# A change to a kernel

A Trainium2 kernel in raw Bass for eight cores. Each change is traced through the code before it is run; then its result is given, and at the end why.

## The inputs

From the reference program:

~~~python
D_MODEL = 1024
BATCH = 1
SEQ = 1024
DEPTH = 1
CHUNK = 64
Q_BLOCK = 128
MEM_LEN = 256
POOL_WIDTH = D_MODEL
POOL_WINDOWS = (2, 4, 8, 16)
POOL_GROUPS = len(POOL_WINDOWS)
POOL_GROUP_DIM = POOL_WIDTH // POOL_GROUPS
DIFF_HEADS = 8
DIFF_HEAD_DIM = 64
DIFF_WIDTH = DIFF_HEADS * 2 * DIFF_HEAD_DIM
LAMBDA_INIT_BASE = 0.8
LAMBDA_INIT_AMP = 0.6
LAMBDA_INIT_RATE = 0.3
REL_BUCKETS = 32
REL_MAX_DIST = 128
CROSS_HEADS = 4
CROSS_HEAD_DIM = D_MODEL // CROSS_HEADS
D_FF = 4 * D_MODEL
IN_WIDTH = POOL_WIDTH + 3 * DIFF_WIDTH
EPS = 1e-6
NEG_INF = -1e30
kernel_name = "hybrid_pool_diffattn_gated_encoder"
_drawn_inputs = setup_inputs
def setup_inputs(seed: int = 0) -> dict:
    key = jax.random.key(seed)
    ks = jax.random.split(key, 32)
    f32 = jnp.float32
    def nrm(k, shape, fan_in):
        return jax.random.normal(k, shape, f32) * (fan_in ** -0.5)
    def gain(k, shape):
        return 1.0 + 0.05 * jax.random.normal(k, shape, f32)
    L = DEPTH
    return {
        "x": jax.random.normal(ks[0], (BATCH, SEQ, D_MODEL), f32),
        "mem": jax.random.normal(ks[1], (BATCH, MEM_LEN, D_MODEL), f32),
        "norm_mix_g": gain(ks[2], (L, D_MODEL)),
        "w_in": nrm(ks[3], (L, D_MODEL, IN_WIDTH), D_MODEL),
        "w_pool_group": nrm(ks[4], (L, POOL_GROUPS, POOL_GROUP_DIM, POOL_GROUP_DIM), POOL_GROUP_DIM),
        "pool_scale": gain(ks[5], (L, POOL_WIDTH)),
        "w_a_proj": nrm(ks[6], (L, POOL_WIDTH, D_MODEL), POOL_WIDTH),
        "lambda_q1": 0.1 * jax.random.normal(ks[7], (L, DIFF_HEAD_DIM), f32),
        "lambda_k1": 0.1 * jax.random.normal(ks[8], (L, DIFF_HEAD_DIM), f32),
        "lambda_q2": 0.1 * jax.random.normal(ks[9], (L, DIFF_HEAD_DIM), f32),
        "lambda_k2": 0.1 * jax.random.normal(ks[10], (L, DIFF_HEAD_DIM), f32),
        "subln_g": gain(ks[11], (L, 2 * DIFF_HEAD_DIM)),
        "rel_bias": 0.1 * jax.random.normal(ks[12], (REL_BUCKETS, DIFF_HEADS), f32),
        "w_b_proj": nrm(ks[13], (L, DIFF_WIDTH, D_MODEL), DIFF_WIDTH),
        "w_gate": nrm(ks[14], (L, D_MODEL, 2 * D_MODEL), D_MODEL),
        "b_gate": 0.01 * jax.random.normal(ks[15], (L, 2 * D_MODEL), f32),
        "w_out": nrm(ks[16], (L, D_MODEL, D_MODEL), D_MODEL),
        "norm_cross_g": gain(ks[17], (L, D_MODEL)),
        "norm_mem_g": gain(ks[18], (L, D_MODEL)),
        "w_cq": nrm(ks[19], (L, D_MODEL, D_MODEL), D_MODEL),
        "w_ckv": nrm(ks[20], (L, D_MODEL, 2 * D_MODEL), D_MODEL),
        "w_co": nrm(ks[21], (L, D_MODEL, D_MODEL), D_MODEL),
        "norm_mlp_g": gain(ks[22], (L, D_MODEL)),
        "w_ff1": nrm(ks[23], (L, D_MODEL, D_FF), D_MODEL),
        "w_ff2": nrm(ks[24], (L, D_FF, D_MODEL), D_FF),
        "final_norm_g": gain(ks[25], (D_MODEL,)),
    }
def setup_inputs(seed=0):
    import zlib
    import numpy as np
    out = dict(_drawn_inputs(seed))
    spreads = {}
    factors = {'lambda_k1': 200.0,
     'lambda_q2': 8.0,
     'lambda_k2': 8.0,
     'subln_g': 2.698,
     'b_gate': 8.0,
     'norm_cross_g': 8.0,
     'norm_mem_g': 8.0,
     'lambda_q1': 64.0,
     'norm_mlp_g': 6.488}
    for name, (base, spread) in spreads.items():
        noise = np.random.default_rng([zlib.crc32(name.encode()), seed]).standard_normal(out[name].shape)
        drawn = base * np.exp(spread * noise) if base else spread * noise
        out[name] = __import__('jax').numpy.asarray(drawn.astype(out[name].dtype))
    for name, factor in factors.items():
        out[name] = (out[name] * factor).astype(out[name].dtype)
    return out
~~~

## The kernel

This version passes the check below. Parts that the changes do not touch are left out, as marked.

~~~python
from contextlib import ExitStack
import numpy as np
import concourse.bass as bass
import concourse.mybir as mybir
F32 = mybir.dt.float32
F32R = mybir.dt.float32r
ALU = mybir.AluOpType
ACT = mybir.ActivationFunctionType
AX = mybir.AxisListType
CORES = 8
P = 128
S = 1024
D = 1024
KT = D // P
ST = S // P
HALF = 512
HEADS = 8
DH = 64
# ... lines 19 to 30 left out
KB = 1024
SPLIT_AHEAD = {"u cols": 4, "mixed": 4, "h cross": 4, "co": 3, "h mlp": 3, "cv": 6, "cross scores": 4, "cross probs": 4,
               "up": 3, "down": 4}
V_MIX, V_CROSS, V_MEM, V_MLP, V_POOL, V_SUB = 0, KT, 2 * KT, 3 * KT, 4 * KT, 5 * KT
# ... lines 35 to 43 left out
DONE = {}
# ... lines 45 to 48 left out
BANK = {}
# ... lines 50 to 63 left out
def _place(what, bank=None, high=False):
    if bank is None:
        bank = _turn[0] % 4
        _turn[0] += 1
    BANK[what] = (bank, _fills[bank], _highs[bank])
    _fills[bank] += 1
    _highs[bank] += high
def _step(*step, units=()):
    PLAN.append(step)
    DONE[step] = len(PLAN)
# ... lines 74 to 76 left out
def _transposes(*what, bank=None, high=True):
    if bank is None:
        bank = 6 + _turn[1] % 2
        _turn[1] += 1
    _place(what, bank, high)
    _step(*what)
def _schedule():
# ... lines 84 to 125 left out
    def ck_steps(c, lo=0, hi=2, banks=(None, None)):
        if lo == 0:
            for d in range(2):
                _place(("ck", c, d), banks[d], high=True)
        for j in range(lo, hi):
            _step("ck", c, j, units=[FIRST[("ck", c)] + j])
    def linear(*job, lo=0, hi=4):
        for j in range(lo, hi):
# ... lines 134 to 140 stand in the diff
        _step("v", pair, j, units=[FIRST[("v", pair)], FIRST[("v", pair)] + 1])
    def gate_steps(part):
        if part % 2 == 0:
            _place(("gate", part // 2), 2)
# ... lines 145 to 149 left out
    def sum_squares(half):
        _place(("x squares", half), 5 - half)
        _step("x squares", half)
    def rstd_rows(half):
        _place(("x rows", half), 5)
# ... lines 155 to 160 left out
    for r in range(3):
        _transposes("own", r, bank=(6, 7, 4)[r])
# ... lines 163 to 170 left out
    for i in range(2):
        _place(("q", i), i)
    linear("q", 0, hi=2)
    for i in range(4):
# ... lines 175 to 181 stand in the diff
        _place(("scores", h, 0), 4)
        _step("scores", h, 0)
        if last:
# ... lines 185 to 187 left out
        _place(("scores", h, 1), 4)
        _step("scores", h, 1)
# ... lines 190 to 194 left out
        for i in range(2):
            _transposes("probs", h, i, high=False)
# ... lines 197 to 200 left out
        _place(("attend", h), 1 if last else 3)
        _step("attend", h)
        if last:
            ck_steps(1, lo=1)
# ... lines 205 to 211 stand in the diff
    _turn[0] = 0
    def u_steps(i):
        _place(("u", i))
# ... lines 215 to 217 left out
    def two(name, after={}, banks=(None, None)):
        for i in range(2):
            _place((name, i), banks[i])
# ... lines 221 to 295 left out
        before, slot, step = min(slots, key=lambda s: s[:2])
# ... lines 297 to 300 left out
HIGH_ACT = FIRST["ck", 1]
HIGH_AHEAD = 2
# ... lines 303 to 319 left out
       for slot, before, step in _slots(RAW_POOLS)]
LOADS = [sum(RAW[v][0] == RAW[u][0] for v in range(u + 1)) for u in range(len(UNITS))]
SPLIT = [(slot, LAST_READ[before] if before >= 0 else step) for slot, before, step in _slots(SPLIT_POOLS)]
def build(nc, t, out):
    ctx = ExitStack()
    with ctx:
        origin = (nc.sbuf_base + 63) // 64 * 64
        def at(name, shape, offset, dt=F32):
            n = 4
            for s in shape[1:]:
                n *= s
            assert origin + offset + n <= nc.sbuf_top, name
            return nc.alloc_sbuf_tensor_at(name, shape, dt, offset=origin + offset)
# ... lines 333 to 345 stand in the diff
        XDIAG = [XT[i][:, KT - 1, :] for i in range(2)]
        XSQ = at("own_squared", [P, D], 112 * KB)
# ... lines 348 to 379 left out
        def keep(name, shape, dt=F32):
            nonlocal o
            offset_of[name] = o
            n = 4
            for s in shape[1:]:
                n *= s
            tensor = at(name, shape, o, dt)
            o += (n + 31) // 32 * 32
            return tensor
        H = keep("residual", [P, D])
        XRSTD = at("x_rstd", [P, S], offset_of["residual"])
# ... lines 391 to 402 left out
        GATE = keep("gates", [P, 2 * D])
        O = keep("attn_out", [P, HEADS, P])
        COLS = keep("columns", [P, P + NVEC + 1])
        IDN = COLS[:, 0:P]
        CC = COLS[:, P:P + NVEC]
        HON = COLS[0:HALO, P + NVEC:]
        GSUB = keep("subln", [P, 1])
        SS = keep("sum_squares", [P, NSTAT])
        VAR = keep("variance", [P, NSTAT])
        SQR = keep("root", [P, NSTAT])
# ... lines 413 to 418 stand in the diff
        SCL = keep("out_factor", [P, HEADS])
        CMX = keep("cross_max", [P, CHEADS])
        CNM = keep("cross_neg_max", [P, CHEADS])
        CLS = keep("cross_sums", [P, CHEADS])
        CRL = keep("cross_recips", [P, CHEADS])
# ... lines 424 to 430 stand in the diff
                WR.append(at(f"w_raw_{len(WR)}", [P, KT * P], start + i * slot_bytes))
        TABLE = at("bias_table", [32, BL + HEADS], shared)
# ... lines 433 to 440 left out
        banks = [ctx.enter_context(nc.psum_tensor(f"bank{b}", [P, HALF], F32)) for b in range(4)]
        SC = ctx.enter_context(nc.psum_tensor("score_banks", [P, 2 * HALF], F32))
        TP = ctx.enter_context(nc.psum_tensor("transpose_banks", [P, 2 * HALF], F32))
        PS = [b[:, :] for b in banks] + [SC[:, 0:HALF], SC[:, HALF:], TP[:, 0:HALF], TP[:, HALF:]]
        def sem(name):
            return ctx.enter_context(nc.semaphore(name))
# ... lines 447 to 458 left out
        x_squared = sem("x_squared")
        x_summed = sem("x_summed")
# ... lines 461 to 467 stand in the diff
        mask_loaded = sem("mask_loaded")
        mask_set = sem("mask_set")
# ... lines 470 to 475 stand in the diff
        mem_t_loaded = sem("mem_t_loaded")
        mem_hi = sem("mem_hi")
# ... lines 478 to 515 left out
        def in_sbuf(*what):
            bank, n, _ = BANK[what]
            return bank_free[bank], n + 1
        def tiles(ap):
            return ap.rearrange("p (k c) -> p k c", c=P)
        def high_taken(*what):
            bank, _, n = BANK[what]
            return bank_hi[bank], n + 1
# ... lines 524 to 528 left out
        def mem_low(engine, waits, i):
            ks = slice(4 * i, 4 * i + 4)
            waits.wait_ge(mem_hi, i + 1)
            engine.tensor_tensor(MNL[:, ks, :], MT[:, ks, :], MNH[:, ks, :].bitcast(F32),
                                 ALU.subtract).then_inc(mem_lo[i], 1)
        def pooled_low(engine, waits, g):
            waits.wait_ge(pooled_hi, g + 1)
            engine.tensor_tensor(PLL[:, g], PL[:, g], PLH[:, g].bitcast(F32), ALU.subtract).then_inc(pooled_lo[g], 1)
        @block.sync
        def _(sp):
            def load_units(lo, hi):
                for u in range(lo, hi):
# ... lines 541 to 544 left out
                    if after:
                        kind, n = after
                        if kind == "unit":
                            sp.wait_ge(w_lo, n + 1)
                        else:
                            sp.wait_ge(tensor_done, n)
# ... lines 551 to 558 left out
            sp.dma_start(TABLE[:], t["bias_table"]).then_inc(table_loaded, 16)
            load_x(0)
            load_units(1, 3)
            sp.dma_start(XS[:], t["x_own"][0:P, :]).then_inc(own_loaded, 16)
            sp.dma_start(XHALO[:], t["x_own"][P:XW, :]).then_inc(own_loaded, 16)
            load_x(1)
            sp.dma_start(ROWS[:], t["rows"].partition_broadcast(P)).then_inc(rows_loaded, 16)
            load_units(3, 4)
            for i in range(3):
                sp.wait_ge(*in_sbuf("bias rows", i))
            sp.dma_start(row_scratch, BR[:]).then_inc(bias_stored, 16)
            sp.wait_ge(tensor_done, DONE["own", 2])
            sp.dma_start(MASK[:], t["front_mask"].partition_broadcast(P)).then_inc(mask_loaded, 16)
            sp.wait_ge(bias_stored, 16)
            def load_bias(h):
                if h:
                    sp.wait_ge(*in_sbuf("scores", h - 1, 1))
                src = row_scratch[h:h + 1, 0:1]
                sp.dma_start(BT[:], bass.AP(src.tensor, src.offset, [[1, P], [1, S]])).then_inc(bias_loaded, 16)
            def store_pooled(n):
                half, g = divmod(n, GROUPS)
                sp.wait_ge(pooled, n + 1)
                c = slice((2 * g + half) * HALF, (2 * g + half + 1) * HALF)
                sp.dma_start(pooled_scratch[:, c], PB[:, n % 2, :]).then_inc(pooled_stored[n % 2], 16)
            load_bias(0)
            load_units(4, 7)
            sp.wait_ge(x_lo, KT + KT // 2)
            sp.wait_ge(x_summed, KT - 1 + KT // 2 - 1)
            for i in range(2):
                sp.dma_start(MN[:, i, :], t["mem"][0, i * P:(i + 1) * P, :]).then_inc(mem_loaded, 16)
# ... lines 589 to 597 left out
            for i in range(4):
                sp.wait_ge(*in_sbuf("mem", i))
            sp.dma_start(mem_scratch, MTS[:].rearrange("p k m -> p (k m)")).then_inc(mem_stored, 16)
            sp.wait_ge(mem_stored, 16)
            sp.dma_start(GATE[:], t["b_gate"][0].partition_broadcast(P)).then_inc(gate_bias_loaded, 16)
            for h in range(1, HEADS):
# ... lines 604 to 606 left out
                if h == HEADS - 1:
                    load_units(loaded, loaded + 2)
                    loaded += 2
                    sp.wait_ge(tensor_done, DONE["k", h, 0, 1])
                    sp.dma_start(MT[:].rearrange("p k m -> p (k m)"), mem_scratch).then_inc(mem_t_loaded, 16)
                    load_units(loaded, loaded + 2)
                    loaded += 2
                    for i in range(2):
# ... lines 615 to 621 stand in the diff
            sp.dma_start(FG[:], t["final_norm_g"].partition_broadcast(P)).then_inc(final_gain_loaded, 16)
            load_units(FIRST["out", 0], len(UNITS))
            for i in range(2):
                sp.wait_ge(out_ready, i + 1)
                c = slice(i * HALF, (i + 1) * HALF)
                sp.dma_start(out[:, c], NAT[1][:, c]).then_inc(out_stored, 16)
            sp.wait_ge(out_stored, 32)
        @block.gpsimd
        def _(pool):
            def high_parts(lo, hi):
                for u in range(lo, hi):
# ... lines 633 to 636 left out
                    nc.gpsimd.tensor_scalar(WH[slot][:], WR[RAW[u][0]][:], 1.0, 1.0, ALU.mult,
                                            ALU.mult).then_inc(w_hi, 1)
            def mask_bias(h):
                pool.wait_ge(bias_loaded, 16 * (h + 1))
                nc.gpsimd.tensor_tensor(BT[:], BT[:], MASK[:], ALU.add).then_inc(bias_ready, 1)
            def windows(lo, hi):
                for n in range(lo, hi):
# ... lines 644 to 652 left out
                    nc.gpsimd.tensor_tensor(dst[:, :, 0:width], src[:, :, 0:width], src[:, :, w:w + width],
                                            ALU.add).then_inc(window, 1)
            def sum_squares(half, lo, hi):
                sums = XRSTD[:, half * HALF:(half + 1) * HALF]
                for k in range(lo, hi):
                    pool.wait_ge(x_squared, KT * half + k + 1)
                    done = (KT - 1) * half + k - 1
                    if k > 1:
                        pool.wait_ge(x_summed, done)
                    nc.gpsimd.tensor_tensor(sums, XTSQ[0][:, 0, :] if k == 1 else sums,
                                            XTSQ[k // 4][:, k % 4, :], ALU.add).then_inc(x_summed, 1)
# ... lines 664 to 669 left out
            pool.wait_ge(x_summed, 2 * (KT - 1))
            nc.gpsimd.memset(MASK[P // 2:P, S - DH:S], NEG * DH ** 0.5).then_inc(mask_set, 1)
# ... lines 672 to 684 left out
        def _(pe):
            mm = nc.tensor.matmul
            def fill(what):
                bank, n, _ = BANK[what]
                if n:
                    pe.wait_ge(bank_free[bank], n)
                return PS[bank]
            def wait_taken(*what):
                pe.wait_ge(*in_sbuf(*what))
# ... lines 694 to 728 left out
            def v_job(pair, j):
                acc = fill(("v", pair, j))
                u = FIRST["v", pair]
                for i in range(2):
                    half, tile = divmod(2 * j + i, 4)
                    c = slice(tile * P, (tile + 1) * P)
                    for k in range(KT):
                        if k % 4 == 0:
                            wh, wl = unit(u + k // 4)
# ... lines 738 to 752 stand in the diff
                columns(("probs", h, i), PM[:, 0, :], i)
            def attend(h):
                acc = fill(("attend", h))
# ... lines 756 to 758 left out
                for i in range(ST):
                    if i % 4 == 0:
                        wait_taken("probs", h, i // 4)
                    ins = mm(acc[:, 0:P], AT[:, i, :], VS[:, 2 * i + h % 2, :], start=(i == 0), stop=(i == ST - 1))
                ins.then_inc(tensor_done, 1)
            def ck_job(c, lo=0, hi=2):
                accs = [fill(("ck", c, d)) if lo == 0 else PS[BANK["ck", c, d][0]] for d in range(2)]
# ... lines 766 to 806 left out
            def sum_squares(half):
                acc = fill(("x squares", half))
                pe.wait_ge(x_summed, (KT - 1) * (half + 1))
# ... lines 810 to 813 left out
            def rstd_rows(half):
                acc = fill(("x rows", half))
                pe.wait_ge(x_diagonals, half + 1)
                mm(acc, ONES[:], XDIAG[half], start=True, stop=True).then_inc(tensor_done, 1)
# ... lines 818 to 971 left out
            for i in range(2):
                wait_taken("cross scores", i)
# ... lines 974 to 1001 left out
        def _(act):
            A = nc.scalar.activation
            high = HIGH_ACT
            def high_for(*step, ahead=None):
                nonlocal high
                needed = NEEDS[DONE[step] - 1]
                if ahead is None:
                    ahead = SPLIT_AHEAD.get(step[0], 2) + HIGH_AHEAD
                while high < min(len(UNITS), needed + ahead):
# ... lines 1011 to 1013 left out
                    act.wait_ge(w_loaded[RAW[high][0]], 16 * LOADS[high])
                    if after:
                        act.wait_ge(tensor_done, after)
                    A(WH[slot][:], WR[RAW[high][0]][:], ACT.Copy).then_inc(w_hi_act, 1)
                    high += 1
                assert high >= min(needed, len(UNITS)), step
            def finished(*step):
                if DONE[step] >= DONE["scores", HEADS - 1, 0]:
                    high_for(*step)
                act.wait_ge(tensor_done, DONE[step])
            def signal_high(ins, *what):
                ins.then_inc(bank_hi[BANK[what][0]], 1)
            def square(what, src, out, column, scale=1.0):
                if SQUARED[what] > 1:
                    act.wait_ge(squared, SQUARED[what] - 1)
                A(out, src, ACT.Square, scale=scale, accum_out=column).then_inc(squared, 1)
            def root(name, c0, n):
                act.wait_ge(var_ready, NORM[name])
                A(SQR[:, c0:c0 + n], VAR[:, c0:c0 + n], ACT.Sqrt).then_inc(root_ready, 1)
            def x_high(half, k):
                act.wait_ge(x_loaded[4 * half + k // 2], 16)
                A(XTH[:, half, k, :], XT[half][:, k, :], ACT.Copy,
                  scale=CC[:, V_MIX + k:V_MIX + k + 1]).then_inc(x_hi, 1)
            def x_square(half, k):
                if half:
                    act.wait_ge(x_summed, max(k, 1))
                A(XTSQ[k // 4][:, k % 4, :], XT[half][:, k, :], ACT.Square).then_inc(x_squared, 1)
            def x_roots(half):
                act.wait_ge(*in_sbuf("x squares", half))
                c = slice(C_X + 4 * half, C_X + 4 * half + 4)
                A(SQR[:, c], VAR[:, c], ACT.Sqrt).then_inc(x_root, 1)
            def rstd_row(half):
                finished("x rows", half)
                A(XRSTD[:, half * HALF:(half + 1) * HALF], PS[BANK["x rows", half][0]],
                  ACT.Copy).then_inc(bank_free[BANK["x rows", half][0]], 1)
# ... lines 1049 to 1059 stand in the diff
                for j in range(lo, hi):
                    finished("v", pair, j)
                    act.wait_ge(x_rstd, 1 + j // 2)
                    for i in range(2):
                        n = 2 * j + i
                        ins = A(VS[:, 2 * n:2 * n + 2, :], tiles(PS[BANK["v", pair, j][0]])[:, 2 * i:2 * i + 2, :],
# ... lines 1066 to 1072 stand in the diff
                finished(*what)
                signal_high(A(dst, PS[BANK[what][0]].rearrange("p (k c) -> p k c", c=P), ACT.Copy, scale=scale), *what)
            def probs_out(h, i):
                finished("probs", h, i)
                signal_free(A(AT[:, 4 * i:4 * i + 4, :], tiles(PS[BANK["probs", h, i][0]]), ACT.Copy), "probs", h, i)
            def head_square(h):
                act.wait_ge(*in_sbuf("attend", h))
                square(("head", h), O[:, h, :], OSQ[:], SS[:, C_SUB + h:C_SUB + h + 1], scale=RL[:, h, 0:1])
            act.dma_start(COLS[:], t["columns"]).then_inc(columns_loaded, 16)
            act.wait_ge(stats_set, 1)
            A(SQR[:, C_OWN:C_OWN + 2], SS[:, C_OWN:C_OWN + 2], ACT.Sqrt).then_inc(root_ready, 1)
# ... lines 1084 to 1101 left out
            for r in range(3):
                ks = slice(3 * r, min(3 * r + 3, KT))
                act.wait_ge(own_t, r + 1)
                signal_high(A(XOH[:, ks, :], XR[:, ks, 0:P], ACT.Copy), "own", r)
            x_roots(0)
# ... lines 1107 to 1114 stand in the diff
            for i in range(2):
                square(("mem", i), MN[:, i, :], MSQ[:], SS[:, C_MEM + i:C_MEM + i + 1])
            v_out(0, 2, 3)
            rstd_row(1)
            root("mem", C_MEM, 2)
            act.wait_ge(rstd_ready, NORM["mem"])
# ... lines 1121 to 1127 stand in the diff
                finished("mem", i)
                bank = BANK["mem", i][0]
                for n in range(2):
                    k = 2 * i + n
                    ins = A(MTS[:, k, :], PS[bank][:, n * MEM:(n + 1) * MEM], ACT.Copy,
                            scale=CC[:, V_MEM + k:V_MEM + k + 1])
                ins.then_inc(bank_free[bank], 1)
# ... lines 1135 to 1146 stand in the diff
            A(LAM[:, 2:4], LAM[:, 0:2], ACT.Exp).then_inc(lam_exp, 1)
# ... lines 1148 to 1159 stand in the diff
                if h in (1, 3, 5):
                    v_out((h + 1) // 2)
            act.wait_ge(mem_t_loaded, 16)
            for i in range(2):
                A(MNH[:, 4 * i:4 * i + 4, :], MT[:, 4 * i:4 * i + 4, :], ACT.Copy).then_inc(mem_hi, 1)
            def pooled_high(g):
                A(PLH[:, g], PL[:, g], ACT.Copy).then_inc(pooled_hi, 1)
            h = HEADS - 1
            for m in range(2):
                high_for("scores", h, m)
                exp(h, m)
            def ck_high(c):
                finished("ck", c, 1)
                for d in range(2):
                    signal_high(A(CKH[:, 2 * c + d, :], PS[BANK["ck", c, d][0]][:, 0:MEM], ACT.Copy), "ck", c, d)
# ... lines 1175 to 1188 left out
            for h in range(HEADS):
                A(O[:, h, :], O[:, h, :], ACT.Copy, scale=SCL[:, h:h + 1]).then_inc(heads_scaled, 1)
# ... lines 1191 to 1193 left out
            for j in range(4):
                act.wait_ge(*in_sbuf("gate", j))
            A(GATE[:], GATE[:], ACT.Sigmoid).then_inc(gate_done, 1)
# ... lines 1197 to 1212 left out
            def h_square(name, source, column, i):
                high_for(*source, i, 15 if source[0] == "down" else 3)
                act.wait_ge(*in_sbuf(*source, i))
# ... lines 1216 to 1244 left out
            for i in range(2):
# ... lines 1246 to 1250 left out
                for cl in range(2):
                    c = 2 * i + cl
                    ins = A(NAT[1][:, c * CDH:(c + 1) * CDH], PS[bank][:, cl * CDH:(cl + 1) * CDH], ACT.Copy,
                            scale=CRL[:, c:c + 1])
# ... lines 1255 to 1264 left out
            for i in range(D_FF // HALF):
                finished("up", i, 3)
                bank = BANK["up", i][0]
                A(FN[:, i % 2, :], PS[bank], ACT.Relu, scale=RS[:, C_H2:C_H2 + 1]).then_inc(bank_free[bank], 1)
                act.wait_ge(*in_sbuf("up", i))
                A(FN[:, i % 2, :], FN[:, i % 2, :], ACT.Square).then_inc(ff_squared, 1)
# ... lines 1271 to 1277 left out
        def _(dve):
# ... lines 1279 to 1286 left out
            def split_for(*step, ahead=None):
                nonlocal split
                needed = NEEDS[DONE[step] - 1]
                if ahead is None:
                    ahead = SPLIT_AHEAD.get(step[0], 2)
                while split < min(len(UNITS), needed + ahead):
                    slot, after = SPLIT[split]
                    if after > DONE[step]:
                        break
                    if split < HIGH_ACT:
                        dve.wait_ge(w_hi, split + 1)
                    else:
                        dve.wait_ge(w_hi_act, split + 1 - HIGH_ACT)
                    V.tensor_tensor(WL[slot][:], WR[RAW[split][0]][:], WH[slot][:].bitcast(F32),
                                    ALU.subtract).then_inc(w_lo, 1)
                    split += 1
                assert split >= needed + min(ahead, 0), step
            def finished(*step):
                split_for(*step)
                dve.wait_ge(tensor_done, DONE[step])
            def bank_of(*what):
                return PS[BANK[what][0]]
            def signal_free(ins, *what):
                ins.then_inc(bank_free[BANK[what][0]], 1)
            def rstd(name, last, c0, n, count, halves=False):
# ... lines 1312 to 1315 left out
                V.tensor_scalar(VAR[:, c], SS[:, c], 1.0 / count, EPS, ALU.mult, ALU.add).then_inc(var_ready, 1)
# ... lines 1317 to 1319 left out
            def columns_low(hi, lo, *what, scale=None):
                split_for(*what)
                dve.wait_ge(*high_taken(*what))
                if scale is None:
                    ins = V.tensor_tensor(lo, tiles(bank_of(*what)), hi.bitcast(F32), ALU.subtract)
                else:
                    ins = V.scalar_tensor_tensor(out=lo, in0=tiles(bank_of(*what)), scalar=scale, in1=hi.bitcast(F32),
# ... lines 1327 to 1330 left out
            def x_low(half, lo, hi):
                for k in range(lo, hi):
                    dve.wait_ge(x_hi, KT * half + k + 1)
                    V.scalar_tensor_tensor(out=XTL[:, half, k, :], in0=XT[half][:, k, :],
                                           scalar=CC[:, V_MIX + k:V_MIX + k + 1],
                                           in1=XTH[:, half, k, :].bitcast(F32), op0=ALU.mult,
                                           op1=ALU.subtract).then_inc(x_lo, 1)
            def x_norm(half):
                c = slice(C_X + 4 * half, C_X + 4 * half + 4)
                dve.wait_ge(tensor_done, DONE["x squares", half])
                signal_free(V.tensor_scalar(VAR[:, c], bank_of("x squares", half)[:, 0:4], 1.0 / D, EPS, ALU.mult,
                                            ALU.add), "x squares", half)
# ... lines 1343 to 1346 left out
                V.tensor_tensor(tiles(XDIAG[half]), RS[:, c].unsqueeze(2).broadcast_to([P, 4, P]),
                                IDN.unsqueeze(1).broadcast_to([P, 4, P]), ALU.mult).then_inc(x_diagonals, 1)
            def k_scale(h, half, ahead=None):
# ... lines 1350 to 1357 stand in the diff
                ks = own_tiles(r)
                n = ks.stop - ks.start
                finished("own", r)
                V.tensor_tensor(XR[:, ks, :], bank_of("own", r)[:, 0:n * XW].rearrange("p (k c) -> p k c", c=XW),
                                CC[:, V_MIX + ks.start:V_MIX + ks.stop].unsqueeze(2).broadcast_to([P, n, XW]),
                                ALU.mult).then_inc(own_t, 1)
            def own_low(r):
                ks = own_tiles(r)
                dve.wait_ge(*high_taken("own", r))
                signal_free(V.tensor_tensor(XOL[:, ks, :], XR[:, ks, 0:P], XOH[:, ks, :].bitcast(F32), ALU.subtract),
                            "own", r)
            def pool_group(n):
                half, g = divmod(n, GROUPS)
                ks = slice(4 * half, 4 * half + 4)
# ... lines 1372 to 1379 left out
                V.scalar_tensor_tensor(out=staged, in0=sums[:, :, 0:P], scalar=mean, in1=XR[:, ks, 0:P],
                                       op0=ALU.mult, op1=ALU.subtract)
                e = slice(P - HALO, P)
                follows(V.tensor_tensor(EDGE[:], sums[:, :, e],
# ... lines 1384 to 1407 stand in the diff
                follows(V.tensor_scalar(CMB[:, h:h + 1], RL[:, h, 1:2], LAM[:, 5:6], LS[:, h, 0:1], ALU.mult, ALU.mult))
                V.scalar_tensor_tensor(out=PM[:, 0, :], in0=PM[:, 1, :], scalar=CMB[:, h:h + 1], in1=PM[:, 0, :],
                                       op0=ALU.mult, op1=ALU.add).then_inc(probs_ready, 1)
            def probs_splits(h):
                for i in range(2):
                    split_for("probs", h, i)
            def head_out(h):
                finished("attend", h)
                signal_free(V.tensor_scalar(O[:, h, :], bank_of("attend", h)[:, 0:P], 1.0, None, ALU.mult), "attend", h)
            def gate_in(j):
# ... lines 1418 to 1420 left out
                signal_free(V.tensor_tensor(g, bank_of("gate", j), g, ALU.add), "gate", j)
# ... lines 1422 to 1425 left out
            for i in range(3):
                dve.wait_ge(tensor_done, DONE["bias rows", i])
# ... lines 1428 to 1430 left out
            V.tensor_scalar(XS[:], XS[:], RS[:, C_OWN:C_OWN + 1], None, ALU.mult).then_inc(own_scaled, 1)
            V.tensor_scalar(XHALO[:], XHALO[:], RS[0:HALO, C_OWN + 1:C_OWN + 2], HON[:, 0:1], ALU.mult,
                            ALU.mult).then_inc(own_scaled, 1)
# ... lines 1434 to 1441 left out
            for i in range(2):
                V.tensor_tensor_reduce(out=LV[:, 2 * i, :], in0=LV[:, 2 * i, :], in1=LV[:, 2 * i + 1, :], scale=1.0,
                                       scalar=0.0, op0=ALU.mult, op1=ALU.add,
                                       accum_out=LAM[:, i:i + 1]).then_inc(lam_dot, 1)
            follows(V.tensor_scalar(GSUB[:], CC[:, V_SUB:V_SUB + 1], 1.0 - LAMBDA_INIT, None, ALU.mult))
            dve.wait_ge(bias_stored, 16)
# ... lines 1448 to 1454 stand in the diff
            rstd("mem", ("mem", 1), C_MEM, 2, D)
            pool_group(2)
# ... lines 1457 to 1481 stand in the diff
            follows(V.tensor_tensor(LAM[:, 4:5], LAM[:, 3:4], LAM[:, 2:3], ALU.subtract))
            V.tensor_scalar(LAM[:, 5:6], LAM[:, 4:5], -LAMBDA_INIT, None, ALU.add).then_inc(lam_ready, 1)
            dve.wait_ge(lam_ready, 1)
            for h in range(HEADS - 1):
                bias_scores(h, 0)
                if h == 0:
                    pool_group(6)
                bias_scores(h, 1)
                if h == 0:
# ... lines 1491 to 1504 stand in the diff
                head_out(h)
                if h % 2:
                    gate_in(h // 2)
# ... lines 1508 to 1514 stand in the diff
                    split_for("gate", h + 1, 1, ahead=0)
# ... lines 1516 to 1522 stand in the diff
                    signal_free(V.tensor_tensor(CKL[:, 2 * c + d, :], bank_of("ck", c, d)[:, 0:MEM],
                                                CKH[:, 2 * c + d, :].bitcast(F32), ALU.subtract), "ck", c, d)
            bias_scores(h, 0)
            split_for("ck", 0, 1, ahead=0)
# ... lines 1527 to 1533 stand in the diff
            head_out(h)
            for g in range(1, GROUPS):
                pooled_low(V, dve, g)
# ... lines 1537 to 1543 stand in the diff
            for i in range(2):
                ks = slice(4 * i, 4 * i + 4)
                columns_low(AH[0][:, ks, :], AL[0][:, ks, :], "u cols", i)
            def scaled_columns(gain, *what):
                i = what[1]
                finished(*what)
                scaled = tiles(T32[:, i, :])
                V.tensor_tensor(scaled, tiles(bank_of(*what)),
                                CC[:, gain + 4 * i:gain + 4 * i + 4].unsqueeze(2).broadcast_to([P, 4, P]),
                                ALU.mult).then_inc(scaled_t, 1)
            def scaled_low(a, *what):
                i = what[1]
                ks = slice(4 * i, 4 * i + 4)
                dve.wait_ge(*high_taken(*what))
                signal_free(V.tensor_tensor(AL[a][:, ks, :], tiles(T32[:, i, :]), AH[a][:, ks, :].bitcast(F32),
                                            ALU.subtract), *what)
            def gated_b(i):
# ... lines 1561 to 1563 left out
                signal_free(V.tensor_tensor(NAT[0][:, c], bank_of("b", i), GATE[:, D + i * HALF:D + (i + 1) * HALF],
                                            ALU.mult), "b", i)
            def gated_a(i):
                c = slice(i * HALF, (i + 1) * HALF)
                finished("a", i, 3)
                signal_free(V.tensor_tensor(GATE[:, c], bank_of("a", i), GATE[:, c], ALU.mult), "a", i)
                dve.wait_ge(*in_sbuf("a", i))
                V.tensor_tensor(NAT[0][:, c], NAT[0][:, c], GATE[:, c], ALU.add).then_inc(merged, 1)
# ... lines 1572 to 1574 left out
            for i in range(2):
                scaled_low(1, "mixed", i)
            gated_b(1)
# ... lines 1578 to 1584 stand in the diff
                finished(job, i, last)
                signal_free(V.tensor_tensor(H[:, c], bank_of(job, i), H[:, c], ALU.add), job, i)
            dve.wait_ge(residual_loaded, 16)
            for i in range(2):
                add_to_h("out", i, 3)
            for i in range(2):
# ... lines 1591 to 1597 stand in the diff
                split_for("cv", i, 3)
                c = slice(i * HALF, (i + 1) * HALF)
                for m in range(2):
                    dve.wait_ge(*high_taken("cv", i, m))
                    signal_free(V.tensor_tensor(CVL[:, m, c], bank_of("cv", i, m), CVH[:, m, c].bitcast(F32),
                                                ALU.subtract), "cv", i, m)
            columns_low(AH[0][:, 4:8, :], AL[0][:, 4:8, :], "cq cols", 1)
            cv_splits(0)
            for i in range(2):
                cs = slice(2 * i, 2 * i + 2)
                finished("cross scores", i)
                follows(V.reduce_max(CMX[:, cs], bank_of("cross scores", i).rearrange("p (c m) -> p c m", c=2), AX.X))
                V.tensor_scalar(CNM[:, cs], CMX[:, cs], -(CDH ** -0.5), None, ALU.mult).then_inc(cross_neg, 1)
            for i in range(2):
                cs = slice(2 * i, 2 * i + 2)
                dve.wait_ge(*in_sbuf("cross scores", i))
# ... lines 1614 to 1646 left out
            for i in range(2):
                c = slice(i * HALF, (i + 1) * HALF)
                V.scalar_tensor_tensor(out=NAT[1][:, c], in0=H[:, c], scalar=RS[:, C_H3:C_H3 + 1], in1=FG[:, c],
                                       op0=ALU.mult, op1=ALU.mult).then_inc(out_ready, 1)
# ... lines 1651 to 1691 left out
~~~

## The check

Each version is built for the chip and then run in the instruction-level simulator with its race detector on. The run must end, and the outputs must be finite and agree with the reference within bounds. A version can fail by a data race, a semaphore race, a deadlock, NaN or inf, wrong values, a read of memory that it has not written, or a refusal by the build. The simulator fills memory that was never written with NaN and refuses most reads of bytes that still belong to an earlier tile.

## Change 1, to the kernel above

~~~diff
--- before.py
+++ after.py
@@ -134,7 +134,7 @@
             _step(*job, j, units=[UNIT[job, j]])
     def k_part(h, half, part):
         if part == 0:
-            _place(("k", h, half), half, high=True)
+            _place(("k", h, half), half)
         _step("k", h, half, part, units=[FIRST[("k", h)]])
     def v_job(pair, j):
         _place(("v", pair, j), 2 + j % 2 if pair == 0 else j % 2)
@@ -175,7 +175,7 @@
         _transposes("mem", i, bank=(6, 7, 2, 6)[i], high=False)
     linear("q", 0, lo=2)
     linear("q", 1, hi=1)
-    _transposes("q heads", 0, bank=6)
+    _transposes("q heads", 0, bank=6, high=False)
     linear("q", 1, lo=1)
     for h in range(HEADS):
         last = h == HEADS - 1
@@ -205,7 +205,7 @@
         else:
             gate_steps(h)
             if h == 1:
-                _transposes("q heads", 1, bank=7)
+                _transposes("q heads", 1, bank=7, high=False)
             if h % 2:
                 for j in range(4):
                     v_job((h + 1) // 2, j)
@@ -333,13 +333,12 @@
         XTH = at("x_t_hi", [P, 2, KT, HALF], 0, F32R)
         XTL = at("x_t_lo", [P, 2, KT, HALF], 32 * KB, F32R)
         VS = at("values", [P, 2 * ST, P], 64 * KB)
-        KS = at("keys_hi_lo", [P, 2, S], 80 * KB, F32R)
+        KS = at("keys", [P, S], 80 * KB)
         PM = at("scores", [P, 2, S], 88 * KB)
         AT = at("probs_t", [P, ST, P], 96 * KB)
         BT = at("bias_tile", [P, S], 104 * KB)
         MASK = at("mask", [P, S], 108 * KB)
-        QD = at("q_hi_twice", [P, HEADS, 2, P], 112 * KB, F32R)
-        QL = at("q_lo_twice", [P, HEADS, 2, P], 120 * KB, F32R)
+        QT = at("q_t", [P, HEADS, P], 112 * KB)
         XT = [at(f"x_t_{i}", [P, KT, HALF], (64, 88)[i] * KB) for i in range(2)]
         XS = at("own_natural", [P, D], 104 * KB)
         XHALO = at("halo_natural", [HALO, D], 108 * KB)
@@ -413,6 +412,7 @@
         RS = keep("rstd", [P, NSTAT])
         LAM = keep("lambda_parts", [P, 8])
         NM = keep("neg_max", [P, 2, 2])
+        NMH = keep("neg_max_halves", [P, 2, 2])
         LS = keep("exp_sums", [P, HEADS, 2])
         RL = keep("exp_recips", [P, HEADS, 2])
         CMB = keep("map1_factor", [P, HEADS])
@@ -424,7 +424,7 @@
         ROWS = keep("rows", [P, 4 * DH + GROUPS * HALO])
         LV = ROWS[:, 0:4 * DH].rearrange("p (i c) -> p i c", c=DH)
         FIX = ROWS[:, 4 * DH:].rearrange("p (g c) -> p g c", c=HALO)
-        OSQ = keep("head_squared", [P, P])
+        OSQ = H[:, 0:P]
         for start, count in ((offset_of["own_t"], 1), (offset_of["own_t_hi"], 2), (offset_of["attn_out"], 1),
                              (offset_of["gates"], 2), (64 * KB, 4), (32 * KB, 4)):
             for i in range(count):
@@ -461,7 +461,6 @@
         x_root = sem("x_root")
         x_rstd = sem("x_rstd")
         x_diagonals = sem("x_diagonals")
-        k_scaled = sem("k_scaled")
         columns_loaded = sem("columns_loaded")
         table_loaded = sem("table_loaded")
         rows_loaded = sem("rows_loaded")
@@ -470,6 +469,7 @@
         bias_stored = sem("bias_stored")
         bias_loaded = sem("bias_loaded")
         bias_ready = sem("bias_ready")
+        neg_max_ready = sem("neg_max_ready")
         gate_bias_loaded = sem("gate_bias_loaded")
         mem_loaded = sem("mem_loaded")
         mem_stored = sem("mem_stored")
@@ -615,7 +615,8 @@
                         sp.wait_ge(pooled_stored[i], 16 * GROUPS)
                     sp.dma_start(PL[:].rearrange("p g k c -> p (g k c)"), pooled_scratch).then_inc(pooled_loaded, 16)
                 load_units(loaded, split_before_bias(h))
-            sp.wait_ge(k_scaled, 2 * HEADS)
+            for half in range(2):
+                sp.wait_ge(*in_sbuf("k", HEADS - 1, half))
             sp.dma_start(H[:], t["x_own"][0:P, :]).then_inc(residual_loaded, 16)
             load_units(split_before_bias(HEADS - 1), FIRST["out", 0])
             sp.wait_ge(tensor_done, DONE["attend", HEADS - 1])
@@ -738,15 +739,15 @@
                         ins = product(acc[:, i * 2 * P:(i + 1) * 2 * P], XTH[:, half, k, c], XTL[:, half, k, c], wh[:, k % 4, :],
                                       wl[:, k % 4, :], k == 0, k == KT - 1)
                 ins.then_inc(tensor_done, 1)
-            def scores(h, m):
-                fill(("scores", h, m))
-                if m == 0:
-                    for half in range(2):
-                        wait_taken("k", h, half)
+            def scores(h, half):
+                fill(("scores", h, half))
+                wait_taken("k", h, half)
+                if half == 0:
                     wait_taken("q heads", h // 4)
-                for c in range(0, S, HALF):
-                    mm(SC[:, c:c + HALF], QD[:, h, m, :], KS[:, m, c:c + HALF], start=True, stop=False)
-                    ins = mm(SC[:, c:c + HALF], QL[:, h, m, :], KS[:, m, c:c + HALF], start=False, stop=True)
+                r = slice(half * HALF, (half + 1) * HALF)
+                for m in range(2):
+                    d = slice(m * DH, (m + 1) * DH)
+                    ins = mm(PS[4 + m], QT[d, h, :], KS[d, r], start=True, stop=True)
                 ins.then_inc(tensor_done, 1)
             def probs_transposes(h, i):
                 pe.wait_ge(probs_ready, h + 1)
@@ -1049,11 +1050,6 @@
             def take(dst, *job, step, scale=1.0):
                 finished(*step)
                 A(dst, PS[BANK[job][0]], ACT.Copy, scale=scale).then_inc(bank_free[BANK[job][0]], 1)
-            def k_high(h, half):
-                act.wait_ge(k_scaled, 2 * h + half + 1)
-                r = slice(half * HALF, (half + 1) * HALF)
-                A(KS[0:DH, 0, r], PS[half][0:DH, :], ACT.Copy)
-                signal_high(A(KS[DH:P, 1, r], PS[half][DH:P, :], ACT.Copy), "k", h, half)
             def signal_free(ins, *what):
                 ins.then_inc(bank_free[BANK[what][0]], 1)
             def v_out(pair, lo=0, hi=4):
@@ -1066,7 +1062,7 @@
                                 ACT.Copy, scale=RS[:, C_X + n:C_X + n + 1])
                     signal_free(ins, "v", pair, j)
             def exp(h, m):
-                act.wait_ge(*in_sbuf("scores", h, m))
+                act.wait_ge(neg_max_ready, h + 1)
                 A(PM[:, m, :], PM[:, m, :], ACT.Exp, scale=-1.0, bias=NM[:, h % 2, m:m + 1],
                   accum_out=LS[:, h, m:m + 1]).then_inc(exp_done, 1)
             def columns_high(dst, *what, scale=1.0):
@@ -1107,8 +1103,6 @@
             v_out(0, 0, 1)
             v_out(0, 1, 2)
             rstd_row(0)
-            act.wait_ge(x_summed, 2 * (KT - 1))
-            k_high(0, 0)
             x_roots(1)
             act.wait_ge(mem_loaded, 32)
             act.wait_ge(x_summed, 2 * (KT - 1))
@@ -1121,7 +1115,6 @@
             for i in range(2):
                 A(MN[:, i, :], MN[:, i, :], ACT.Copy,
                   scale=RS[:, C_MEM + i:C_MEM + i + 1]).then_inc(mem_scaled, 1)
-            k_high(0, 1)
             v_out(0, 3, 4)
             act.wait_ge(bias_stored, 16)
             for i in range(4):
@@ -1135,12 +1128,7 @@
             take(QN[:, 0:HALF], "q", 0, step=("q", 0, 3))
             def q_high(i):
                 finished("q heads", i)
-                bank = PS[BANK["q heads", i][0]].rearrange("p (h c) -> p h c", c=P)
-                hs = slice(4 * i, 4 * i + 4)
-                A(QD[0:DH, hs, 0, :], bank[0:DH], ACT.Copy)
-                A(QD[DH:P, hs, 0, :], bank[0:DH], ACT.Copy)
-                A(QD[0:DH, hs, 1, :], bank[DH:P], ACT.Copy)
-                signal_high(A(QD[DH:P, hs, 1, :], bank[DH:P], ACT.Copy), "q heads", i)
+                signal_free(A(QT[:, 4 * i:4 * i + 4, :], tiles(PS[BANK["q heads", i][0]]), ACT.Copy), "q heads", i)
             q_high(0)
             take(QN[:, HALF:], "q", 1, step=("q", 1, 3))
             act.wait_ge(lam_dot, 2)
@@ -1148,12 +1136,10 @@
             for h in range(HEADS - 1):
                 for m in range(2):
                     exp(h, m)
-                k_high(h + 1, 0)
                 if h == 0:
                     act.wait_ge(pooled, 2 * GROUPS)
                 for i in range(2):
                     probs_out(h, i)
-                k_high(h + 1, 1)
                 head_square(h)
                 if h == 1:
                     q_high(1)
@@ -1350,8 +1336,10 @@
                 split_for("k", h, half, 1, ahead=ahead)
                 dve.wait_ge(*in_sbuf("x rows", half))
                 dve.wait_ge(tensor_done, DONE["k", h, half, 1])
-                V.tensor_tensor(PS[half], PS[half], XRSTD[:, half * HALF:(half + 1) * HALF],
-                                ALU.mult).then_inc(k_scaled, 1)
+                if h == 0:
+                    dve.wait_ge(x_summed, 2 * (KT - 1))
+                r = slice(half * HALF, (half + 1) * HALF)
+                signal_free(V.tensor_tensor(KS[:, r], PS[half], XRSTD[:, r], ALU.mult), "k", h, half)
             def own_tiles(r):
                 return slice(3 * r, min(3 * r + 3, KT))
             def own_gain(r):
@@ -1384,24 +1372,24 @@
                                         FIX[:, g, :].unsqueeze(1).broadcast_to([P, KT // 2, HALO]), ALU.mult))
                 V.scalar_tensor_tensor(out=staged[:, :, e], in0=EDGE[:], scalar=mean, in1=XR[:, ks, e], op0=ALU.mult,
                                        op1=ALU.subtract).then_inc(pooled, 1)
-            def k_low(h, half, ahead=None):
+            def k_splits(h, half, ahead=None):
                 split_for("k", h, half, 1, ahead=ahead)
-                dve.wait_ge(*high_taken("k", h, half))
-                r = slice(half * HALF, (half + 1) * HALF)
-                V.tensor_tensor(KS[DH:P, 0, r], PS[half][0:DH, :], KS[0:DH, 0, r].bitcast(F32), ALU.subtract)
-                signal_free(V.tensor_tensor(KS[0:DH, 1, r], PS[half][DH:P, :], KS[DH:P, 1, r].bitcast(F32),
-                                            ALU.subtract), "k", h, half)
             def v_splits(pair, lo=0, hi=4):
                 for j in range(lo, hi):
                     split_for("v", pair, j, ahead=None if pair else 0)
-            def bias_scores(h, m):
-                split_for("scores", h, m, ahead=0)
-                dve.wait_ge(tensor_done, DONE["scores", h, m])
+            def bias_scores(h, half):
+                split_for("scores", h, half, ahead=0)
+                dve.wait_ge(tensor_done, DONE["scores", h, half])
                 dve.wait_ge(bias_ready, h + 1)
-                signal_free(V.tensor_tensor_reduce(out=PM[:, m, :], in0=SC[:, :], in1=BT[:], scale=-(DH ** -0.5),
-                                                   scalar=3e38, op0=ALU.add, op1=ALU.min,
-                                                   accum_out=NM[:, h % 2, m:m + 1]), "scores", h, m)
-                split_for("scores", h, m)
+                r = slice(half * HALF, (half + 1) * HALF)
+                for m in range(2):
+                    ins = V.tensor_tensor_reduce(out=PM[:, m, r], in0=PS[4 + m], in1=BT[:, r], scale=-(DH ** -0.5),
+                                                 scalar=3e38, op0=ALU.add, op1=ALU.min, accum_out=NMH[:, half, m:m + 1])
+                signal_free(ins, "scores", h, half)
+                if half:
+                    dve.wait_ge(*in_sbuf("scores", h, 1))
+                    V.tensor_tensor(NM[:, h % 2, :], NMH[:, 0, :], NMH[:, 1, :], ALU.min).then_inc(neg_max_ready, 1)
+                split_for("scores", h, half)
             def combine(h):
                 dve.wait_ge(exp_done, 2 * h + 2)
                 follows(V.reciprocal(RL[:, h, :], LS[:, h, :]))
@@ -1448,7 +1436,7 @@
             v_splits(0, 1, 2)
             k_scale(0, 0, ahead=0)
             x_norm(1)
-            k_low(0, 0, ahead=0)
+            k_splits(0, 0, ahead=0)
             pool_group(0)
             pool_group(1)
             split_for("q", 0, 1, ahead=0)
@@ -1457,25 +1445,16 @@
             k_scale(0, 1, ahead=0)
             pool_group(3)
             v_splits(0, 2, 3)
-            k_low(0, 1, ahead=0)
+            k_splits(0, 1, ahead=0)
             split_for("q", 0, 2, ahead=1)
             pool_group(4)
             pool_group(5)
             split_for("q", 0, 3, ahead=2)
             v_splits(0, 3, 4)
-            def q_low(i):
+            def q_splits(i):
                 split_for("q heads", i, ahead=3 - i)
-                dve.wait_ge(*high_taken("q heads", i))
-                bank = bank_of("q heads", i).rearrange("p (h c) -> p h c", c=P)
-                hs = slice(4 * i, 4 * i + 4)
-                for m in range(2):
-                    r = slice(m * DH, (m + 1) * DH)
-                    for rr in range(2):
-                        ins = V.tensor_tensor(QL[rr * DH:(rr + 1) * DH, hs, m, :], bank[r],
-                                              QD[r, hs, m, :].bitcast(F32), ALU.subtract)
-                signal_free(ins, "q heads", i)
             split_for("q", 0, 3)
-            q_low(0)
+            q_splits(0)
             split_for("q", 1, 3)
             split_for("scores", 0, 0, ahead=0)
             dve.wait_ge(lam_exp, 1)
@@ -1491,14 +1470,14 @@
                     pool_group(7)
                 combine(h)
                 k_scale(h + 1, 0)
-                k_low(h + 1, 0)
+                k_splits(h + 1, 0)
                 probs_splits(h)
                 if h % 2 or h == HEADS - 2:
                     split_for("gate", h, 1, ahead=1)
                 k_scale(h + 1, 1)
                 if h % 2 and h < HEADS - 2:
                     split_for("v", (h + 1) // 2, 0, ahead=-1)
-                k_low(h + 1, 1)
+                k_splits(h + 1, 1)
                 if h == 0:
                     for i in range(2):
                         dve.wait_ge(pooled_stored[i], 16 * GROUPS)
@@ -1508,7 +1487,7 @@
                 if h in (0, 2, 4):
                     split_for("scores", h + 1, 0, ahead=1)
                 if h == 1:
-                    q_low(1)
+                    q_splits(1)
                 if h % 2:
                     v_splits((h + 1) // 2)
                 if h == HEADS - 2:
@@ -1516,7 +1495,7 @@
                     mem_low(V, dve, 0)
             h = HEADS - 1
             mem_low(V, dve, 1)
-            def ck_low(c):
+            def ck_splits(c):
                 split_for("ck", c, 1)
                 for d in range(2):
                     dve.wait_ge(*high_taken("ck", c, d))
@@ -1527,7 +1506,7 @@
             bias_scores(h, 1)
             gate_in(h // 2)
             combine(h)
-            ck_low(0)
+            ck_splits(0)
             probs_splits(h)
             pooled_low(V, dve, 0)
             split_for("ck", 1, 1)
@@ -1537,7 +1516,7 @@
             split_for("u", 1, 1, ahead=0)
             rstd("subln", ("head", h), C_SUB, HEADS, P)
             V.tensor_tensor(SCL[:], RS[:, C_SUB:C_SUB + HEADS], RL[:, :, 0], ALU.mult).then_inc(head_factors, 1)
-            ck_low(1)
+            ck_splits(1)
             for i in range(2):
                 ks = slice(4 * i, 4 * i + 4)
                 columns_low(PTH[:, ks, :], PTL[:, ks, :], "heads", i, scale=GSUB[:, 0:1])
@@ -1578,7 +1557,7 @@
             for i in range(2):
                 gated_a(i)
             columns_low(AH[0][:, 0:4, :], AL[0][:, 0:4, :], "merged", 0)
-            ck_low(2)
+            ck_splits(2)
             columns_low(AH[0][:, 4:8, :], AL[0][:, 4:8, :], "merged", 1)
             def add_to_h(job, i, last):
                 c = slice(i * HALF, (i + 1) * HALF)
@@ -1591,7 +1570,7 @@
                 scaled_columns(V_CROSS, "h cross", i)
             for i in range(2):
                 scaled_low(1, "h cross", i)
-            ck_low(3)
+            ck_splits(3)
             rstd("h1", ("h1", 1), C_H1, 1, D, halves=True)
             columns_low(AH[0][:, 0:4, :], AL[0][:, 0:4, :], "cq cols", 0)
             def cv_splits(i):
~~~

### Trace

1. Hunks in diff order.
- `k_part`, both `q heads` placements: `high` counts drop, so `bank_hi` is no longer counted there.
- `KS`: `[P,2,S]` F32R becomes `[P,S]` F32, 80–84 KB. `QD`/`QL` become `QT` `[P,HEADS,P]` F32, 112–116 KB.
- New `NMH`; `OSQ` changes from its own 512 bytes to `H[:, 0:P]`.
- Semaphore `k_scaled` goes, `neg_max_ready` comes.
- SP: the wait before the `H` load becomes `in_sbuf("k", 7, half)` for both halves.
- PE `scores(h, half)`: two fp32 matmuls per half, one into bank 4 and one into bank 5.
- ACT: `k_high` and its calls go; `exp` waits `neg_max_ready`; `q_high` is one copy into `QT`.
- DVE: `k_scale` writes `KS` and frees the bank; `bias_scores` runs by half; `k_low`/`q_low` become splits only; `ck_low` is renamed.

2. Are the new matmuls legal? `QT[d, h, :]` is 64 partitions by 128 and `KS[d, r]` is 64 by 512. The output is 512 fp32, one 2 KiB bank. m=0 uses rows 0–63 into `PS[4]`, m=1 rows 64–127 into `PS[5]`. Two row tiles sharing a bank would collide, as the Trainium skill's PSUM page says; here the banks differ. Each product is a group of its own with `start=True`, which clears its own bank only. Legal.

3. Are the DVE operands legal? `V.tensor_tensor(KS[:, r], PS[half], XRSTD[:, r], ALU.mult)` has one PSUM input. `tensor_tensor_reduce` reads `PS[4 + m]` and `BT[:, r]`, again one PSUM input. Both are fine.

4. Counts for k banks: no high part remains, so every `high_taken` for k or q heads must be gone. `k_low` and `q_low`, which called it, are removed, and `k_high`/`q_high` no longer call `signal_high`. `signal_free` on k comes once per fill, now from `k_scale` instead of `k_low`. PE reads it with `wait_taken("k", h, half)`. The counts agree.

5. Can the new wait `x_summed >= 14` in `k_scale(0, 0)` block DVE? 2*(8-1)=14. Just after it, `x_norm(1)` already waited for `("x squares", 1)`, whose PE step waits `x_summed` at 7*2=14. In the old code the result of `k_scale(0,0)` was consumed by `k_high`, itself behind the same 14. So reaching 14 did not need that result, and the wait is satisfiable.

6. `KS` reuse: `k_scale(1, 0)` writes `KS[:, 0:512]`. PE's readers are `scores(0, 0)` and `scores(0, 1)`. `bias_scores(0, 1)` waits `DONE["scores", 0, 1]` earlier on DVE, which covers both. For h=6 writing head 7 the same line holds.

7. Maxima: head 0 writes `NMH[:, 0, :]`, then `NMH[:, 1, :]`, then waits `in_sbuf("scores", 0, 1)`, incremented by the last reduce, then takes the min and raises `neg_max_ready` to 1. `exp(0, m)` waits 1; `exp(3, m)` waits 4; `exp(7, m)` waits 8. `NM[:, h % 2]` is rewritten by head h+2, after `combine` of heads h and h+1 has waited on `exp_done`. Minimum is right, because scores carry a negative scale and the bias is added after `scale=-1.0`.

8. Does `exp(7, 0)` now wait across units that ACT itself must supply? It needs `scores(7, 1)`. DVE splits through `("ck", 0, 1)` between the halves; `HIGH_ACT = FIRST["ck", 1]`, so the ck 0 high parts come from gpsimd. The lines placing the steps between the halves are left out; the printed ones show no cycle.

9. `OSQ = H[:, 0:P]`: what else lies there? `XRSTD = at("x_rstd", [P, S], offset_of["residual"])`, and `H = keep("residual", [P, D])`. So `OSQ`, `H[:, 0:128]` and `XRSTD[:, 0:128]` are the same 512 bytes per partition. `XRSTD` is live until `k_scale(7, 1)`.

10. Run head 0: `head_square(0)` on ACT writes `OSQ[:]` after `in_sbuf("attend", 0)`. DVE issues `k_scale(1, 0)` and `k_scale(1, 1)` before `head_out(0)`, whose completion gives that count, so head 1's keys used good values. Then `k_scale(2, 0)` reads `XRSTD[:, 0:512]`, behind `combine(1)`, whose `exp_done >= 4` comes from ACT work issued after `head_square(0)`. That pair is ordered, and the read gets squares of head 0's output in columns 0–127. Heads 2 to 7 therefore scale keys 0–127 by finite but wrong factors.

11. Now the SP side. SP waits only `in_sbuf("k", 7, 0)` and `in_sbuf("k", 7, 1)`, counts raised by `k_scale(7, *)` during DVE's h=6 trip, then issues `sp.dma_start(H[:], ...)`. `head_square(6)` waits `in_sbuf("attend", 6)`, from `head_out(6)`, which DVE issues after those `k_scale`s. `head_square(7)` needs attend 7, for which SP waits only after the `H` load: `sp.wait_ge(tensor_done, DONE["attend", HEADS - 1])`.

12. Does anything order that DMA with these ACT writes? `square` waits on `squared` and `head_square` on the attend count; neither names `residual_loaded`. The printed wait on `residual_loaded` is DVE's, before `add_to_h("out", ...)`, long after. ACT's call for head 7 is in left-out lines, but the subln statistics cover all eight heads and need it. So an ACT write and a DMA write of `H[:, 0:128]` are unordered. If ACT lands last, the residual itself is spoiled too. Earlier the buffer was separate and no such pair existed.

13. The other new buffer, `NMH`, is its own `keep` of 16 bytes, and the `KS`/`QT` shapes only shrink. The space total cannot be formed, but it grows by 32 bytes and drops 512.

14. Weighing: the aliasing of `OSQ` gives two faults. Overwritten `XRSTD` columns make heads 2–7 wrong on every schedule, visible only in the final comparison. The `H` load against `head_square(6)` is an unordered write pair, which the race detector should report during the run, before any comparison. The forecast is a data race, with wrong values as the alternative if the race went unreported.

Verdict before the run: it fails with a data race (chance of passing: 3 in 100).

### Result

The version read memory that it had not written, or went out of bounds.

~~~text
RuntimeError: Attempt to read data for sbuf tensor x_rstd_98 (id: 55) accessed memory that's potentially conflicting with
  - residual_97 (line 332, 
~~~

## Trying a fix

Steps 9 and 10 already found this fault. In the message, `x_rstd_98` (id 55) is `XRSTD` and `residual_97` is `H`, allocated first at the same offset. The text is cut after line 332, so the reader is inferred: `k_scale(2, 0)`, after `head_square(0)` wrote `OSQ = H[:, 0:P]`. Scratch needs its own bytes; `NM`'s padding can hold `NMH`.

~~~diff
--- before.py
+++ after.py
@@ -412,6 +412,6 @@
         RS = keep("rstd", [P, NSTAT])
         LAM = keep("lambda_parts", [P, 8])
-        NM = keep("neg_max", [P, 2, 2])
-        NMH = keep("neg_max_halves", [P, 2, 2])
+        NM = keep("neg_max", [P, 4, 2])
+        NMH = NM[:, 2:4, :]
         LS = keep("exp_sums", [P, HEADS, 2])
         RL = keep("exp_recips", [P, HEADS, 2])
@@ -425,5 +425,5 @@
         LV = ROWS[:, 0:4 * DH].rearrange("p (i c) -> p i c", c=DH)
         FIX = ROWS[:, 4 * DH:].rearrange("p (g c) -> p g c", c=HALO)
-        OSQ = H[:, 0:P]
+        OSQ = keep("head_squared", [P, P])
         for start, count in ((offset_of["own_t"], 1), (offset_of["own_t_hi"], 2), (offset_of["attn_out"], 1),
                              (offset_of["gates"], 2), (64 * KB, 4), (32 * KB, 4)):
~~~

No square of a head output touches `XRSTD` or the loaded residual any more, so both the stale-owner read and the unordered pair of step 12 go. `NM` with four rows fills 32 bytes, the size to which its 16 were padded, so the kept total equals that of the passing kernel. The halves of `NM` occupy disjoint bytes. The remaining risk is a hidden fault in the left-out step order around head 7 or in buffers near `KS` and `QT`. Chance of passing: 85 in 100.

The patched version passed the check.

The run confirms that separate scratch bytes for `OSQ` cure the fault and that no hidden fault showed in the check; the patched version was not run on a chip. No wait was added. It gives up the 512 bytes per partition that sharing `H` saved. Bytes vacated between 116 and 128 KB would likely hold the scratch too, subject to left-out lines.

## Why change 1 failed

The deciding rule is the check's own: most reads are refused when their bytes now hold another tensor's data, even if the write and the read are ordered. Before the change `OSQ = keep("head_squared", [P, P])` had its own bytes, so `head_square(h)` could not claim columns that `k_scale` still needed.

A chip would be harmed, by the code itself (not run): keys 0 to 127 of heads 2 to 7 would be scaled by squares.

The trace in hindsight. Step 14 went wrong. It called the overwritten columns "visible only in the final comparison", although the check "refuses most reads of bytes that still belong to an earlier tile" and step 9 had named separate allocations over the same bytes. Step 10 holds for a chip, which would use those "finite but wrong" factors; what it did not apply is that the check stops at the read.

Step 14 also ranked the `H` load first. That load follows `in_sbuf("k", HEADS - 1, half)`, so it comes after the keys of head 7 are scaled, long after head 2's read. The unordered pair of steps 11 and 12 is a plausible second fault that the failing run did not reach; the patched version lacks it, because `OSQ` no longer lies in `H`.

Step 5 holds: before the change, `x_norm(1)`, the next DVE call after `k_scale(0, 0, ahead=0)`, already waited behind the same 14, and so did `k_high`, which took the result of `k_scale(0, 0)`.

To carry over. When a scratch buffer is moved into another tensor's bytes, list every tensor allocated over any of those bytes and its last read. Even an ordered write through one allocation makes most later reads through another be refused, before any comparison of values, unless the bytes were first written again through the allocation that is read.
